# A change to a kernel

A Trainium2 kernel in raw Bass. Each change is traced through the code before it is run; then its result is given, and at the end why.

## The inputs

From the reference program:

~~~python
D_MODEL = 1024
BATCH = 1
SEQ = 512
DEPTH = 2
GRID_W = 64
CTX_LEN = 256
HEAD_DIM = 64
D_MIX = D_MODEL
D_MLSTM = D_MIX // 2
D_NA = D_MIX - D_MLSTM
H_MLSTM = D_MLSTM // HEAD_DIM
H_NA = D_NA // HEAD_DIM
N_GATE = 4 * H_MLSTM
D_IN = 4 * D_MLSTM + 3 * D_NA + N_GATE
MLSTM_CHUNK = 64
NA_ROWS_MAX = 8
NA_COLS = 16
D_FF = 4 * D_MODEL
N_MOD = 6
ROPE_BASE = 10000.0
EPS = 1e-6
F_BIAS_LO = 3.0
F_BIAS_HI = 6.0
N_A_LAYERS = DEPTH // 2
N_B_LAYERS = DEPTH - N_A_LAYERS
LRU_WIDTH = D_MODEL
LRU_BLOCKS = 8
LRU_BLOCK_W = LRU_WIDTH // LRU_BLOCKS
CONV_WIDTH = 4
LRU_C = 8.0
HEAD_DIM_2 = 128
Q_HEADS = D_MODEL // HEAD_DIM_2
KV_HEADS = 2
Q_PER_KV = Q_HEADS // KV_HEADS
DILATION_GROUPS = ((128, 1), (512, 4), (2048, 16))
N_GROUPS = len(DILATION_GROUPS)
ATT_BLOCK = 128
ROPE_DIM = HEAD_DIM_2 // 4
ROPE_THETA = 500000.0
FFN_HIDDEN = -(-8 * D_MODEL // (3 * 256)) * 256
NEG_INF = -1e30
_drawn_inputs = setup_inputs
def setup_inputs(seed=0):
    out = dict(first_inputs(seed))
    for name, value in second_inputs(seed + 1).items():
        if name != "x":
            out[name + "_2"] = value
    return out
def setup_inputs(seed=0):
    import zlib
    import numpy as np
    out = dict(_drawn_inputs(seed))
    spreads = {}
    factors = {'norm1_g': 4.801,
     'mlstm_norm_g': 8.0,
     'rpb': 8.0,
     'norm2_g': 3.442,
     'a_gate_a_b_2': 8.0,
     'a_gate_x_b_2': 8.0,
     'kv_norm_2': 5.385,
     'k_norm_2': 8.0,
     'b_norm_2': 8.0,
     'b_q_norm_2': 8.0,
     'b_ffn_norm_2': 7.402}
    for name, (base, spread) in spreads.items():
        noise = np.random.default_rng([zlib.crc32(name.encode()), seed]).standard_normal(out[name].shape)
        drawn = base * np.exp(spread * noise) if base else spread * noise
        out[name] = jnp.asarray(drawn.astype(out[name].dtype))
    for name, factor in factors.items():
        out[name] = (out[name] * factor).astype(out[name].dtype)
    return out
~~~

## The kernel

This version passes the check below. Parts that the changes do not touch are left out, as marked.

~~~python
from contextlib import ExitStack
from dataclasses import dataclass
import numpy as np
import concourse.bass as bass
from concourse import mybir
F32 = mybir.dt.float32
I32 = mybir.dt.int32
ALU = mybir.AluOpType
ACT = mybir.ActivationFunctionType
AX_X = mybir.AxisListType.X
P = 128
D = 1024
DT = D // P
SEQ, CTX = 512, 256
TOK = CTX + SEQ
CT, XT, TT = CTX // P, SEQ // P, TOK // P
DEPTH = 2
HD = 64
# ... lines 19 to 21 left out
ROWS, COLS, WIN = 8, 64, 16
# ... lines 23 to 34 left out
RING = 3
MOD_RING = 3
MOD_TILES = 48
MOD_FIRST = 16
SLOT = 8 * 256
VEC = {}
def _place_vectors():
    at = 0
# ... lines 43 to 46 left out
        VEC[name] = (at, n)
        at += n
    return at
NVEC = _place_vectors()
CON = {"ident": 0, "perm": 128, "cos": 256, "sin": 768, "colmask": 1280, "sign2": 1408, "invf": 1440, "tri": 1441}
NCON = 1697
# ... lines 53 to 92 left out
class Walk:
    def __init__(self):
        self.slot = self.unit = self.fast = 0
    def arrived(self):
# ... lines 97 to 101 left out
class Own:
# ... lines 103 to 107 left out
    def wait(self):
        if self.n:
            self.eng.wait_ge(self.sem, self.n)
def build(nc, xin, wall, wada, cvec, wgate, wlru, vec, bgate, con, mask2, rpb, pos, out, negd):
    with ExitStack() as ctx:
# ... lines 113 to 118 left out
        X_ = sb("X", DT * TOK)
        H_ = sb("H", DT * TOK)
        ring = sb("ring", RING * SLOT)
        B_ = sb("big", 24832)
        S_ = sb("scratch", 4864)
        con_s = sb("con", NCON)
        ones = sb("ones", 32)
        wx = sb("wx", 2 * TOK)
        vec_s = sb("vec", NVEC)
        bg = sb("bg", DEPTH)
        mods = [sb(f"mod{l}", 48 * 2) for l in range(DEPTH)]
        a1 = [sb(f"a1_{l}", 16) for l in range(DEPTH)]
        a2 = [sb(f"a2_{l}", 16) for l in range(DEPTH)]
        g_sq = sb("g_sq", 16)
        half_b = sb("half_b", 16)
        sums = sb("mod_sums", 48 * 2)
# ... lines 135 to 137 left out
        small = sb("small", 512)
# ... lines 139 to 142 left out
        psum = ctx.enter_context(nc.psum_tensor("psum", [P, 8 * 512], F32))
        X = X_[:].rearrange("p (k t) -> p k t", k=DT)
        H = H_[:].rearrange("p (k t) -> p k t", k=DT)
# ... lines 146 to 153 left out
        def bank(b, n=512, parts=P):
            return psum[0:parts, b * 512:b * 512 + n]
        def v(name, k=0, n=1):
            return vec_s[:, VEC[name][0] + k:VEC[name][0] + k + n]
# ... lines 158 to 167 left out
        VM = region(12288, TT, NH, HD + 1)
        OM = region(15408, TT, 512)
        VN = region(18480, TT, 512)
        HS = region(21552, 4, TT, P)
# ... lines 172 to 188 left out
        ROT = [B_[0:ROPE2, 16384 + 512 * i:16896 + 512 * i] for i in range(3)]
        GB = [B_[:, 20504 + 512 * b:21016 + 512 * b] for b in range(2)]
        HKP = region(18432, DT, SEQ)
        Y2 = region(18432, DIL, D)
        M2 = B_[:, 22528:22528 + NMASK2]
        WB = [a.rearrange("p (i d t) -> p i d t", i=2, d=2) for a in
              (S_[:, 1792:3328], S_[:, 3328:4864], B_[:, 18480:20016], B_[:, 20016:21552])]
        QW = [a.rearrange("p (d t) -> p d t", d=2) for a in (wx[:, 0:768], wx[:, 768:1536], S_[:, 0:768], S_[:, 768:1536])]
        VW = S_[:, 0:1560].rearrange("p (t i w) -> p t i w", t=TT, i=2)
# ... lines 198 to 203 stand in the diff
        cb_sig = S_[:, 0:2 * D]
        wg = S_[:, 3840:4864]
        bias_b = [S_[:, b * 1024:(b + 1) * 1024] for b in range(4)]
        Ssb = [S_[:, 1792 + b * 768:1792 + (b + 1) * 768] for b in range(2)]
        PTs = [S_[:, 3328 + b * 768:3328 + (b + 1) * 768] for b in range(2)]
        T2 = [S_[:, b * 512:(b + 1) * 512] for b in range(4)]
        KSQ = [S_[:, 2816 + b * 512:3328 + b * 512] for b in range(4)] + [S_[:, 0:512], B_[:, 24320:24832]]
        QSQ = [B_[:, 18432 + b * 512:18944 + b * 512] for b in range(8)]
        arrived = [sem(f"slot_arrived{r}") for r in range(RING)]
        half_done = sem("half_done")
        acc_free = [sem(f"acc_free{p}") for p in range(2)]
        consts_in = sem("consts_in")
        x_in = [sem(f"x_in{g}") for g in range(4)]
        bias_in = [sem(f"bias_in{b}") for b in range(4)]
        wg_in = sem("wg_in")
# ... lines 219 to 221 left out
        first_in = [sem(f"first_in{g}") for g in range(4)]
        mod_in = [[sem(f"mod_in{q}_{r}") for r in range((MOD_RING, 4)[q])] for q in range(2)]
        mod_used = sem("mod_used")
        cb_in = sem("cb_in")
        opening_acts = sem("opening_acts")
        sq_done = sem("sq_done")
        sums_made = sem("sums_made")
# ... lines 229 to 233 left out
        rstd_ready = sem("rstd_ready")
        scaled_done = sem("scaled_done")
        h_ready = sem("h_ready")
        gates_mm = sem("gates_mm")
# ... lines 238 to 246 left out
        ones_set = sem("ones_set")
# ... lines 248 to 305 left out
        lam_abs = sem("lam_abs")
# ... lines 307 to 370 left out
        sq_sum = [S_[:, 384 * a:384 * (a + 1)] for a in range(2)]
# ... lines 372 to 376 left out
        CHUNKS = [range(TT), range(CT, TT)]
        LAYER_UNITS, LAYER_SLOTS = 32, 50
        NA_FIRST, KEYS_TURN, STATES, UNITS_FROM = 14, (35, 36, 37), (38, 39, 41, 42), 44
# ... lines 380 to 388 stand in the diff
        def rotated(r):
            return KM[:, r, CTX:TOK] if r < 4 else QM[:, r - 4, CTX:TOK]
        def unit_parts(l, u):
            tl = chunk_group(l, u % 2)
            return u // 2, tl, len(tl) * P, tl[0] * P
# ... lines 394 to 434 left out
            return (2, 5)[f // 2], f % 2
        NA0 = [0, len(na_units(0)), len(na_units(0)) + len(na_units(1))]
        NORMS = [True, True, True] + [False] * 5
# ... lines 438 to 451 stand in the diff
                    h = 2 * p + i
                    sp.dma_start(WB[u % 4][:, i, :, 0:n], negd[0:2, h:h + 1, t0:t0 + n].rearrange("d o t -> o d t")
                                 .to_broadcast([P, 2, n])).then_inc(w_in[u % 4], 16)
            def load_query_weights(l, u):
                p, tl, n, t0 = unit_parts(l, u)
                for i in range(2):
                    h = 2 * p + i
                    sp.dma_start(QW[u % 4][64 * i:64 * i + 64, :, 0:n], negd[2:4, h:h + 1, t0:t0 + n].rearrange("d o t -> o d t")
                                 .to_broadcast([64, 2, n])).then_inc(qw_in[u % 4], 16)
            def recurrence_loads(l, s):
                if s == 5:
                    sp.wait_ge(gate_e, l + 1)
                    for i in range(2):
                        sp.dma_start(negd[2 * i:2 * i + 2].rearrange("d r t -> (d r) t"), rows[i]).then_inc(rows_out, 16)
                elif s == 12:
                    sp.wait_ge(rows_out, 32 * (l + 1))
                    sp.wait_ge(nO, NA0[l + 1])
# ... lines 469 to 474 left out
                elif s == 13:
                    sp.wait_ge(delta_done, 4 * l + 4)
                    load_query_weights(l, 2)
                    load_query_weights(l, 3)
                elif s == 14:
                    for u in range(4, 8):
                        sp.wait_ge(pv_done, 8 * l + u - 3)
# ... lines 482 to 484 left out
            for n in range(N_SLOTS):
                r = n % RING
                if n >= RING:
                    if n - RING in FAST:
                        sp.wait_ge(prod[4], FAST[n - RING] + 1)
# ... lines 490 to 495 stand in the diff
                    for i in range(mod_at, min(mod_at + (4 if n == 21 else 2), MOD_TILES)):
                        if i >= 4:
                            sp.wait_ge(mod_used, MOD_TILES - MOD_FIRST + i - 3)
                        sp.dma_start(mod_ring[1][i % 4], wada[MOD_TILES + i]).then_inc(mod_in[1][i % 4], 16)
                        mod_at = i + 1
            assert mod_at == MOD_TILES
            for p in range(2):
                sp.wait_ge(acc_free[p], N_UNITS // 2)
            sp.wait_ge(c21_done, N_FAST)
            sp.dma_start(out, X[:, :, CTX:TOK]).then_inc(out_done, 16)
            sp.wait_ge(out_done, 16)
        @block.tensor
        def _(pe):
            w = Walk()
            def slot_cols(r, k, c, n):
                at = r * SLOT + k * 256 + c
                return ring[:, at:at + n]
            def wait_slot():
                r, n = w.arrived()
                pe.wait_ge(arrived[r], n)
# ... lines 516 to 523 left out
            def project(rhs_x, rhs_c=None, normed=None, after=None, middle=None):
                r = wait_slot()
                for f in range(2):
                    wait_acc()
                    for k in range(8):
                        if normed is not None and f == 0:
                            pe.wait_ge(h_ready, normed + k + 1)
                        mm = pe.matmul(acc(w.unit), slot_cols(r, k, f * P, P), rhs_x(k), start=k == 0, stop=k == 7)
                        if k == (3 if rhs_c is None else 5) and middle is not None:
                            middle(f)
                    if rhs_c is not None:
                        wait_ctx()
                        for k in range(8):
                            mm = pe.matmul(acc_ctx(w.unit), slot_cols(r, k, f * P, P), rhs_c(k), start=k == 0, stop=k == 7)
                    mm.then_inc(half_done, 1)
                    w.unit += 1
                    if after is not None:
                        after(f)
                w.slot += 1
            def fast_stage(st, y_ready=None, between=lambda x, i: None):
# ... lines 544 to 546 left out
                def product(x, i, b, cols, rhs, start, ready=None):
# ... lines 548 to 550 left out
                    for k in range(kt):
# ... lines 552 to 555 left out
                        mm = pe.matmul(fast_bank(st, q, b), lhsT, rhs(k), start=start and k == 0, stop=k == kt - 1,
                                       skip_group_check=True)
# ... lines 558 to 626 left out
            def project_tokens(lhs, with_ctx, after=None, middle=None):
                r = wait_slot()
                for f in range(2):
# ... lines 630 to 641 left out
                    mm.then_inc(half_done, 1)
                    w.unit += 1
                    if after is not None:
                        after(f)
                w.slot += 1
            def norm(n):
                tl = tiles(NORMS[n])
                def column(t, squares, first):
# ... lines 650 to 661 stand in the diff
                            column(t + 8, sq_sum2[a][:, j * P:(j + 1) * P], False)
                    pe.wait_ge(last_squared, n)
                    for t, a, j in sum_tiles(n):
                        if a == 0:
                            mm = column(t, sq_part[0][:, j * P:(j + 1) * P], False)
                            if n == 4:
                                mm = column(t + 8, sq_part[2][:, j * P:(j + 1) * P], False)
                mm.then_inc(ssq_ready, 1)
                pe.wait_ge(diag_done, n + 1)
                for r in range(2 if n == 4 else 1):
                    for t in tl:
                        b, at = (5, t * P) if t < CT else (4 + r, (t - CT) * P)
                        c = 6 + t + 46 * r
                        mm = pe.matmul(psum[:, b * 512 + at:b * 512 + at + P], small[:, c:c + 1].to_broadcast([P, P]), ident,
                                       start=True, stop=True)
                mm.then_inc(rstd_ready, 1)
            def x_of(buf):
                return lambda k: buf[:, k, CTX:TOK]
            def c_of(buf):
                return lambda k: buf[:, k, 0:CTX]
            def gates(l):
                pe.wait_ge(wg_in, 16 * (l + 1))
                for k in range(8):
                    lhsT = wg[:, k * P:(k + 1) * P]
# ... lines 686 to 691 stand in the diff
                    for t in range(TT):
                        pe.transpose(psum[:, b * 512 + t * 64:b * 512 + (t + 1) * 64], src[:, t * P:(t + 1) * P],
                                     ident[0:64, 0:64])
                for p in range(4):
                    for d in range(2):
                        at, r = 3 * 512 + 384 + (2 * p + d) * TT, 32 * d + 2 * p
                        for i in range(2):
                            mm = pe.matmul(psum[64 * i:64 * i + 64, at:at + TT], ident[0:64, r + i:r + i + 1].to_broadcast([64, 64]),
                                           small[0:64, 108:114], start=True, stop=True, skip_group_check=True)
                mm.then_inc(gates_T, 1)
            def rope(l, r):
# ... lines 703 to 707 left out
                pe.matmul(bank(7), perm, rotated(r), start=True, stop=True).then_inc(rope_mm, 1)
# ... lines 709 to 752 left out
            def unit_scores(l, u):
                p, tl, _, _ = unit_parts(l, u)
# ... lines 755 to 765 left out
            def unit_outputs(l, u):
                p, tl, _, _ = unit_parts(l, u)
# ... lines 768 to 994 left out
            def turn_y(srcs, with_ctx, ready=None):
                for i, src in enumerate(srcs):
# ... lines 997 to 999 left out
                    for t in [*range(CT, TT), *(range(CT) if with_ctx else [])]:
                        if t == 0:
                            wait_ctx()
                        to = acc_ctx(w.unit)[:, t * P:(t + 1) * P] if t < CT else acc(w.unit)[:, (t - CT) * P:(t - CT + 1) * P]
                        mm = pe.transpose(to, src(t), ident)
# ... lines 1005 to 1016 stand in the diff
                        mixer_point(l, 4 * s + 2 * f + 1)
                    if s in (8, 9, 12, 13):
# ... lines 1019 to 1025 stand in the diff
                       lambda i: pe.wait_ge(hs_ready, 2 * l + i // 2 + 1))
                for p in range(2):
                    pe.wait_ge(acc_free[p], w.unit // 2)
                pe.wait_ge(num_read, 8 * l + 8)
                pe.wait_ge(nY, NA0[l + 1])
                fast_stage(Y[l], lambda h, k: None)
                norm(2 * l + 1)
# ... lines 1033 to 1043 left out
            for s in range(8):
                project(xq, normed=32 if s == 0 else None,
                        after=lambda f, s=s: lru_gates(2 * s + f - 1) if 1 <= 2 * s + f <= DT else None)
# ... lines 1047 to 1082 left out
            for s in range(3):
                if s == 1:
                    pe.wait_ge(h_ready, 8 * 8)
                project(xq if s == 0 else lambda k: HKP[:, k, :], normed=48 if s == 0 else None,
                        after=sums_between(0) if s == 2 else None)
# ... lines 1088 to 1112 left out
        def _(act):
# ... lines 1114 to 1116 left out
            def copy_unit(dst, scale, with_ctx, columns):
# ... lines 1118 to 1120 left out
                to, src = dst[:, CTX:TOK], acc(w.unit)
                if columns:
                    to, src = by_column(to), by_row(src)
# ... lines 1124 to 1190 left out
            def std(n):
                act.wait_ge(ssq_ready, n + 1)
                t = 0 if NORMS[n] else CT
                act.activation(small[:, t:TT], psum[:, 3072 + t:3072 + TT], ACT.Sqrt, bias=eps_t[:, 0:1],
                               scale=1.0 / D).then_inc(std_done, 1)
                if n == 4:
                    act.wait_ge(std2_in, 1)
                    act.activation(small[:, 64 + t:64 + TT], small[:, 58 + t:58 + TT], ACT.Sqrt, bias=eps_t[:, 0:1],
                                   scale=1.0 / D).then_inc(std_done, 1)
# ... lines 1200 to 1210 left out
            def na_exps(l, u):
                units, u0 = na_units(l), NA0[l]
                p, q = units[u]
                for i in range(2):
# ... lines 1215 to 1218 left out
                    for t in range(CT if q == "c" else 1):
                        x = SX[u % 2][:, i, t * CTX:(t + 1) * CTX] if q == "c" else SX[u % 2][:, i, :]
                        c = 4 * (u % 2) + 2 * i + t
                        ins = act.activation(x, x, ACT.Exp, bias=small[:, 192 + c:193 + c], scale=-1.0,
# ... lines 1223 to 1230 left out
            def na_out(l, u):
# ... lines 1232 to 1234 left out
                src = psum[:, 3584 + 256 * (u % 2):3840 + 256 * (u % 2)]
# ... lines 1236 to 1240 left out
                for at, n, c in NA_COLUMNS[q]:
                    ins = act.activation(y[:, :, c:c + n // ROWS], by_column(src[:, at:at + n]), ACT.Copy)
# ... lines 1243 to 1247 left out
            def ln_root(l, g):
                n = 4 * len(CHUNKS[l])
                act.wait_ge(ln_var, 2 * l + g + 1)
                act.activation(small[:, 144 + n * g:144 + n * (g + 1)], small[:, 96 + n * g:96 + n * (g + 1)], ACT.Sqrt,
                               bias=eps_t[:, 0:1], scale=1.0 / HD).then_inc(ln_std, 1)
# ... lines 1253 to 1257 left out
            def key_copy(l, r):
# ... lines 1259 to 1261 left out
                if r == 2 and l == 0:
                    act.wait_ge(mod_used, MOD_TILES - MOD_FIRST)
                act.activation(KT[:, 2 * r:2 * r + 2, :], psum[:, 1536:2560].rearrange("p (t c) -> p t c", t=2), ACT.Copy)\
                   .then_inc(kv_copied, 1)
            def unit_exps(l, u):
                p, tl, _, _ = unit_parts(l, u)
                act.wait_ge(w_tri, 8 * l + u + 1)
                for i in range(2):
                    for n, t in enumerate(tl):
                        for d in range(2):
                            x, c = WB[u % 4][:, i, d, n * P:(n + 1) * P], t * 64 + 32 * d + 2 * p + i
                            ins = act.activation(x, x, ACT.Exp, bias=aT[:, c:c + 1])
                    ins.then_inc(w_exp, 1)
            def gate_columns(l):
# ... lines 1276 to 1279 left out
                act.activation(wsT[:], bank(7, TT * 64), ACT.Copy).then_inc(gates_Ts, 1)
            def gate_rows(l):
                act.wait_ge(gates_mm, l + 1)
                for g in range(2):
                    at = slice(64 * g, 64 * g + 64)
                    act.activation(rows[g][:, CTX:TOK], bank(4)[at, :], ACT.Identity, bias=bg[at, l:l + 1])
                    ins = act.activation(rows[g][:, 0:CTX], bank(5, CTX)[at, :], ACT.Identity, bias=bg[at, l:l + 1])
                ins.then_inc(gates_copied, 1)
                act.wait_ge(gate_abs, l + 1)
                act.activation(rows[3], rows[2], ACT.Exp, scale=-1.0).then_inc(gate_exp, 1)
            def gate_exps(l):
# ... lines 1291 to 1293 left out
                act.activation(rows[2], rows[2], ACT.Exp)
                act.activation(small[0:64, 108:114], small[0:64, 108:114], ACT.Exp).then_inc(gate_e, 1)
            def mixer_point(l, pt):
                k, n, u = pt - NA_FIRST, len(na_units(l)), pt - UNITS_FROM + 1
                if pt in (11, 12):
                    value_copy(l, pt - 11, 0)
                    value_copy(l, pt - 11, 1)
                if pt == 12:
# ... lines 1302 to 1307 stand in the diff
                    value_copy(l, (pt - 19) // 2, 0)
                if k % 2 == 0 and 4 <= k <= n + 2:
                    na_out(l, k - 4)
# ... lines 1311 to 1325 left out
            def dilated_attention():
# ... lines 1327 to 1331 left out
                def turned(u):
# ... lines 1333 to 1335 left out
                    act.activation(PTs[u % 2][:, 0:512], bank(4), ACT.Copy).then_inc(aPTs, 1)
# ... lines 1337 to 1346 left out
            def turned_y(n0, n, scale, with_ctx, dst):
                for i in range(n):
                    act.wait_ge(yT_ready, n0 + i + 1)
                    if with_ctx:
                        act.activation(H[:, i, 0:CTX], acc_ctx(w.unit), ACT.Copy, scale=scale(i))
# ... lines 1352 to 1365 stand in the diff
                for p in range(2):
                    if l:
# ... lines 1368 to 1376 stand in the diff
                for s in range(14):
                    for f in range(2):
                        mixer_point(l, 4 * s + 2 * f)
                        if l == 0 and s == 10 and f == 0:
                            act.wait_ge(mod_used, MOD_TILES - MOD_FIRST)
                        if s in (8, 9, 12, 13):
                            def dst(t, n, s=s):
# ... lines 1384 to 1388 left out
                            copy_tokens(f, dst, ACT.Copy if s < 10 else ACT.Tanh, 1.0 if s < 10 else 0.5, ctx_on or s < 10)
                        else:
                            buf, at = ((QN, 0), (KN, 0), (VF, 0), (QN, 2), (KN, 2), (VF, 2), (KM, 0), (KM, 2), None, None,
                                       (QM, 0), (QM, 2))[s]
                            query = s in (0, 3, 10, 11)
# ... lines 1394 to 1400 stand in the diff
                std(2 * l + 1)
                shifts(2 * l + 1, 24)
                fast_stage(MLP[l])
            act.dma_start(LW.rearrange("p k g c -> p (k g c)"), wlru).then_inc(lru_w_in, 16)
            std(4)
            def lru_tile(i):
# ... lines 1407 to 1409 left out
                act.activation(LU[:, i, :], bank(b + 1), ACT.Tanh, bias=half_b[:, 8 + i:9 + i], scale=0.5).then_inc(lru_sig, 1)
# ... lines 1411 to 1415 left out
                act.activation(T2[i % 4], LA[:, i, :], ACT.Tanh, bias=back, scale=back).then_inc(lru_exp, 1)
# ... lines 1417 to 1420 left out
            def gelu_tanh(i):
                act.wait_ge(gelu_in, i + 1)
                act.activation(GB[i % 2], GB[i % 2], ACT.Tanh, scale=GELU_C).then_inc(gelu_sig, 1)
            for u in range(2 * DT):
                half(u % 2)
                src = acc(w.unit)
# ... lines 1427 to 1430 left out
                else:
# ... lines 1432 to 1435 left out
                    act.activation(GB[i % 2], src, ACT.Square, scale=0.044715 ** 0.5).then_inc(acc_free[w.unit % 2], 1)
# ... lines 1437 to 1451 left out
            def head_tile(i, f):
                half(f)
                act.activation(K2[:, i, :], acc(w.unit), ACT.Copy, scale=v("k_norm", i // 2)).then_inc(head_copied, 1)
# ... lines 1455 to 1497 left out
        def _(dve):
# ... lines 1499 to 1505 left out
            def step(ins):
                own(ins)
                own.wait()
            def log_sigmoid(dst, x, e, t, z2, p):
                step(dve.tensor_scalar(t, e, 2.0, None, ALU.add))
                step(dve.reciprocal(t, t))
                step(dve.tensor_tensor(e, e, t, ALU.mult))
                step(dve.tensor_tensor(z2, e, e, ALU.mult))
                step(dve.tensor_scalar(p, z2, 1.0 / 17, None, ALU.mult))
                for odd in (15, 13, 11, 9, 7, 5, 3):
                    step(dve.scalar_tensor_tensor(p, p, 1.0 / odd, z2, ALU.add, ALU.mult))
                step(dve.scalar_tensor_tensor(p, p, 1.0, e, ALU.add, ALU.mult))
                step(dve.tensor_scalar(t, x, 0.0, None, ALU.min))
                step(dve.scalar_tensor_tensor(dst, p, -2.0, t, ALU.mult, ALU.add))
            def mod_tile(w_tile, r, junk):
                if own.n > 1:
                    dve.wait_ge(dve_own, own.n - 1)
                for j, out in ((0, junk), (1, w_tile)):
                    own(dve.scalar_tensor_tensor(out, w_tile, 1.0, cb[:, j * D:(j + 1) * D], ALU.mult,
                                                 ALU.mult, accum_out=sums[:, 2 * r + j:2 * r + j + 1]))
# ... lines 1526 to 1532 left out
            def read_modulation(l, r0, r1):
                own.wait()
                m = mods[l][:].rearrange("p (r j) -> p r j", j=2)
                step(dve.tensor_tensor(m[:, r0:r1, :], sums[:].rearrange("p (r j) -> p r j", j=2)[:, r0:r1, :],
                                       v(f"b_ada{l}", r0, r1 - r0).unsqueeze(2).to_broadcast([P, r1 - r0, 2]), ALU.add))
                for a, row, g in ((a1[l], 8, f"norm1_{l}"), (a2[l], 32, f"norm2_{l}")):
                    if r0 <= row < r1:
                        step(dve.scalar_tensor_tensor(a[:].rearrange("p (r j) -> p r j", j=2), m[:, row:row + 8, :], 1.0,
                                                      v(g, 0, 8).unsqueeze(2).to_broadcast([P, 8, 2]), ALU.add, ALU.mult))
# ... lines 1542 to 1555 left out
            def norm(n, gain):
                if n:
                    inverse(n)
                dve.wait_ge(rstd_ready, n + 1)
                for k in range(DT):
                    if n < 4:
                        a = gain
                        if NORMS[n]:
                            dve.scalar_tensor_tensor(H[:, k, 0:CTX], X[:, k, 0:CTX], a[:, 2 * k + 1:2 * k + 2],
                                                     bank(5, CTX), ALU.mult, ALU.mult)
                        dve.scalar_tensor_tensor(H[:, k, CTX:TOK], X[:, k, CTX:TOK], a[:, 2 * k:2 * k + 1], bank(4),
                                                 ALU.mult, ALU.mult).then_inc(scaled_done, 1)
                    else:
                        g = g_sq[:, 8 + k:9 + k] if n == 4 else v(gain, k)
                        dve.scalar_tensor_tensor(H[:, k, CTX:TOK], X[:, k, CTX:TOK], g, bank(4), ALU.mult, ALU.mult)\
                           .then_inc(h_ready, 1)
                if n == 4:
                    own(dve.tensor_copy(rstd_s[:], bank(5)))
                    dve.wait_ge(h_ready, 40)
# ... lines 1575 to 1973 left out
            def dilated_attention():
                def scores(u):
# ... lines 1976 to 1984 left out
                    for i in (1, 2):
                        a = 344 + (i * 8 + h) * 4 + q
                        c0 = 128 + i * P
                        ins = dve.scalar_tensor_tensor(x[:, c0:c0 + P], psum[:, s + c0:s + c0 + P], small[:, a:a + 1],
# ... lines 1989 to 1991 left out
                    ins.then_inc(aRead, 1)
                    own.wait()
# ... lines 1994 to 1999 left out
                def finish(u):
# ... lines 2001 to 2006 left out
                    dve.tensor_scalar(Y2[:, q, h * P:(h + 1) * P], bank(6 + c, P), r, None, ALU.mult).then_inc(aY, 1)
                for u in range(len(ATTN)):
# ... lines 2009 to 2011 left out
                    if u == 3:
                        query_scales(3, 296, 312)
                    if u == 14:
# ... lines 2015 to 2049 stand in the diff
                    mixer_point(l, pt)
                    if ctx_on and pt == 37:
                        read_modulation(0, MOD_FIRST, MOD_TILES)
                ln_scale(l, 1)
# ... lines 2054 to 2072 left out
            def lru_input(i):
# ... lines 2074 to 2076 left out
                dve.scalar_tensor_tensor(XC[:, i, :], LA[:, i, :], 1.0, T2[i % 4], ALU.add, ALU.mult).then_inc(lru_v, 1)
            def gelu_cube(i):
                dve.wait_ge(acc_free[i % 2], (w.unit + DT + i) // 2 + 1)
                dve.scalar_tensor_tensor(GB[i % 2], GB[i % 2], 1.0, GT[:, i, :], ALU.add, ALU.mult).then_inc(gelu_in, 1)
# ... lines 2081 to 2084 left out
            def gated(i):
                dve.wait_ge(gelu_sig, i + 1)
                dve.scalar_tensor_tensor(GT[:, i, :], GB[i % 2], 1.0, GT[:, i, :], ALU.add, ALU.mult).then_inc(gelu_done, 1)
                dve.wait_ge(gelu_done, i + 1)
                own.wait()
# ... lines 2090 to 2103 left out
                    own(dve.scalar_tensor_tensor(x, x, v("final_g", u - 1), rstd_s[:], ALU.mult, ALU.mult))
# ... lines 2105 to 2113 left out
            for k in range(DT):
                dve.scalar_tensor_tensor(phases(HKP[:, k, :]), by_phase(X[:, k, CTX:TOK]), v("kv_norm", k),
                                         by_phase(bank(4)), ALU.mult, ALU.mult).then_inc(h_ready, 1)
            def rotate(i):
# ... lines 2118 to 2123 left out
                dve.tensor_tensor(x, x, t, ALU.add).then_inc(q_roped, 1)
# ... lines 2125 to 2129 left out
            def scale_key(i):
                dve.wait_ge(k_bc, i + 1)
                dve.wait_ge(q_roped, i + 1)
                dve.tensor_tensor(K2[:, i, :], K2[:, i, :], bank(4 + i % 2), ALU.mult).then_inc(k_normed, 1)
            for i in range(4):
                rotate(i)
            dve.wait_ge(half_done, 2 * (w.slot - w.fast + 4))
# ... lines 2137 to 2161 left out
            fast_stage(YB)
            norm(7, "b_ffn")
            mix_hidden_input(SW1)
            fast_stage(SW1)
# ... lines 2166 to 2172 stand in the diff
                    pool.wait_ge(mod_used, used)
                pool.dma_start(mod_ring[q][i % size], wada[tile]).then_inc(mod_in[q][i % size], 16)
            mixes = 0
            def mix_weights(st, after=lambda x: None):
                nonlocal mixes
                for x, (kind, g, s) in enumerate(st.slots()):
                    q, slot = st.q0 + x, st.slot0 + x
                    r, kt = slot % RING, st.k_half(kind, g)
# ... lines 2181 to 2183 left out
                    pool.wait_ge(arrived[r], 16 * (slot // RING + 1))
# ... lines 2185 to 2188 left out
                    if x == 1 and kind == "in":
                        pool.wait_ge(h_ready, st.h0 + DT)
                    if st.kind == "relu" and kind == "out" and s == 1:
                        pool.wait_ge(hid_mid, st.pairs(g))
                    pool.tensor_tensor(s1, a21, a22, ALU.add).then_inc(combo_own, 1)
                    pool.tensor_tensor(s3, a11, a21, ALU.subtract)
                    pool.wait_ge(combo_own, mixes + 1)
                    pool.tensor_tensor(s2, s1, a11, ALU.subtract).then_inc(combo_own, 1)
                    pool.wait_ge(combo_own, mixes + 2)
# ... lines 2198 to 2206 stand in the diff
                    b = bias_b[h % 4].rearrange("p (c r) -> p c r", r=ROWS)
                    pool.tensor_tensor(b, b, colmask.unsqueeze(2).to_broadcast([P, P, ROWS]), ALU.add)\
                        .then_inc(bias_ready, 1)
                def weigh_values(p):
# ... lines 2211 to 2216 left out
                    for d in range(2):
                        ins = pool.tensor_tensor(VW[:, :, :, 65 * d:65 * d + 65], VM[:, :, 2 * p:2 * p + 2, :],
                                                 ws[:, :, d, 2 * p:2 * p + 2].unsqueeze(3).to_broadcast([P, TT, 2, HD + 1]), ALU.mult)
                    ins.then_inc(vw_ready, 1)
                def add_triangles(u):
                    p, tl, n, t0 = unit_parts(l, u)
                    pool.wait_ge(w_in[u % 4], loaded(l, u))
                    for d in range(2):
                        x = WB[u % 4][:, :, d, 0:n].rearrange("p i (t c) -> p i t c", c=P)
                        ins = pool.tensor_tensor(x, x, tri[d].unsqueeze(1).unsqueeze(1).to_broadcast([P, 2, len(tl), P]), ALU.add)
                    ins.then_inc(w_tri, 1)
# ... lines 2228 to 2288 left out
def _constants():
    con = np.zeros((P, NCON), np.float32)
# ... lines 2291 to 2307 left out
    con[m, 1408] = np.where(first, -1.0, 1.0)
# ... lines 2309 to 2331 left out
    wada = f["w_ada"].reshape(DEPTH, D, MOD_TILES, P).transpose(0, 2, 3, 1).reshape(DEPTH * MOD_TILES, P, D)
    wgate = np.zeros((P, DEPTH, 8, 2, 64), np.float32)
    bgate = np.zeros((2, 64, DEPTH), np.float32)
# ... lines 2335 to 2372 left out
    vec = np.zeros((P, NVEC), np.float32)
    for name, (at, n) in VEC.items():
        vec[:, at:at + n] = vecs[name].reshape(n, P).T
    con, mask2 = _constants()
# ... lines 2377 to 2404 left out
~~~

## The check

Each version is built for the chip and then run in the instruction-level simulator with its race detector on. The run must end, and the outputs must be finite and agree with the reference within bounds. A version can fail by a data race, a semaphore race, a deadlock, NaN or inf, wrong values, a read of memory that it has not written, or a refusal by the build. The simulator fills memory that was never written with NaN and refuses most reads of bytes that still belong to an earlier tile. The race detector takes semaphore waits and drains, with what follows from them, as order. Queue order serves between TensorE's matmuls and transposes, except in the row-tile case below; on another engine it does not order a compute instruction's write after an earlier compute instruction's read, whatever the distance. It also counts as data races, when nothing orders them, two engines on one PSUM bank and 32-partition quadrant, reads included; two matmuls from different row tiles of one tiling mode into one bank and quadrant; and two Pool instructions in which different Q7 cores both read or both write the same 16 partitions, the cores being counted from each operand's start partition. A wait on an engine's compute instruction covers its earlier compute instructions. Most reads of SBUF or PSUM bytes last written under another tensor's name are refused, padding included.

## Change 1, to the kernel above

~~~diff
--- before.py
+++ after.py
@@ -198,6 +198,7 @@
         CS = region(9216, 4, 10, HD + 1)
         wsT = num_b
         first_tiles = [B_[:, t * D:(t + 1) * D] for t in range(MOD_FIRST)]
+        rstd_all = S_[:, 1024:1024 + TOK]
         mod_ring = [[B_[:, r * D:(r + 1) * D] for r in range(MOD_RING)],
                     [B_[:, 18432 + r * D:18432 + (r + 1) * D] for r in range(4)]]
         mod_junk = [B_[:, 15408:16432], B_[:, 23600:24624]]
@@ -380,9 +381,13 @@
         def block_unit(l, slot, f):
             u = LAYER_UNITS * l + 2 * slot + f
             return u % 2, u // 2 + 1
+        FIRST_UNITS = 4
         def acc(u, n=512):
-            return bank(u % 2, n)
+            return bank((0, 1, 3, 7)[u] if u < FIRST_UNITS else u % 2, n)
         def acc_ctx(u):
+            if u < FIRST_UNITS:
+                at = (2, 6)[u // 2] * 512 + u % 2 * CTX
+                return psum[:, at:at + CTX]
             return bank(2, CTX)
         def rotation(pt):
             return {27: 0, 29: 1, 31: 2, 33: 3, 42: 4, 44: 5, 46: 6, 48: 7}.get(pt)
@@ -438,14 +443,18 @@
         @block.sync
         def _(sp):
             sp.dma_start(cb[:], cvec.to_broadcast([P, 2 * D])).then_inc(cb_in, 16)
-            for dst, src in ((con_s[:], con), (vec_s[:], vec), (bg[:], bgate)):
-                sp.dma_start(dst, src).then_inc(consts_in, 16)
+            sp.dma_start(vec_s[:], vec).then_inc(cb_in, 16)
+            sp.dma_start(bg[:], bgate).then_inc(consts_in, 16)
             sp.dma_start(pos_s[0:ROPE2, :], pos.to_broadcast([ROPE2, SEQ])).then_inc(consts_in, 16)
-            sp.wait_ge(first_in[0], 16)
             for g in range(4):
                 at = slice(2 * g * TOK, 2 * (g + 1) * TOK)
                 sp.dma_start(X_[:, at], xin[:, at]).then_inc(x_in[g], 16)
-            sp.wait_ge(first_in[2], 16)
+            def first_modulation(k):
+                sp.dma_start(B_[:, 2 * k * D:2 * (k + 1) * D].rearrange("p (t c) -> p t c", c=D),
+                             wada[k:k + 9:8].rearrange("t p c -> p t c")).then_inc(first_in[k // 2], 16)
+            first_modulation(0)
+            sp.dma_start(con_s[:], con).then_inc(consts_in, 16)
+            first_modulation(1)
             def load_weights(l, u):
                 p, tl, n, t0 = unit_parts(l, u)
                 for i in range(2):
@@ -490,6 +499,9 @@
                     else:
                         sp.wait_ge(half_done, 2 * (n - RING - sum(f < n - RING for f in FAST)) + 2)
                 sp.dma_start(ring[:, r * SLOT:(r + 1) * SLOT], wall[n]).then_inc(arrived[r], 16)
+                if n == 1:
+                    for k in range(2, DT):
+                        first_modulation(k)
                 if n < DEPTH * LAYER_SLOTS:
                     recurrence_loads(n // LAYER_SLOTS, n % LAYER_SLOTS)
                 if 20 < n < 20 + 25:
@@ -650,12 +662,11 @@
                     c = 6 * 512 + t
                     return pe.matmul(psum[:, c:c + 1], squares, ones[:, 0:1], start=first, stop=True, skip_group_check=True)
                 if n == 0:
-                    for k in range(DT):
-                        pe.wait_ge(sq_done, k + 1)
-                        for t in tl:
-                            mm = column(t, H[:, k, t * P:(t + 1) * P], k == 0 and t == tl[0])
+                    pe.wait_ge(sums_made, 1)
+                    for t in tl:
+                        mm = column(t, H[:, 0, t * P:(t + 1) * P], t == tl[0])
                 else:
-                    pe.wait_ge(sums_made, n)
+                    pe.wait_ge(sums_made, n + 1)
                     for i, (t, a, j) in enumerate(sum_tiles(n)):
                         column(t, sq_sum[a][:, j * P:(j + 1) * P], i == 0)
                         if n == 4:
@@ -686,6 +697,26 @@
                     pe.matmul(bank(4), lhsT, H[:, k, CTX:TOK], start=(k == 0), stop=(k == 7))
                     mm = pe.matmul(bank(5, CTX), lhsT, H[:, k, 0:CTX], start=(k == 0), stop=(k == 7))
                 mm.then_inc(gates_mm, 1)
+            def first_units():
+                for n in range(2):
+                    pe.wait_ge(arrived[n], 16)
+                pe.wait_ge(wg_in, 16)
+                for k in range(DT):
+                    pe.wait_ge(h_ready, k + 1)
+                    for n in range(2):
+                        for f in range(2):
+                            pe.matmul(acc_ctx(2 * n + f), slot_cols(n, k, f * P, P), H[:, k, 0:CTX], start=k == 0 and f == 0,
+                                      stop=k == 7, skip_group_check=True)
+                        for f in range(2):
+                            mm = pe.matmul(acc(2 * n + f), slot_cols(n, k, f * P, P), H[:, k, CTX:TOK], start=k == 0, stop=k == 7)
+                            if k == 7:
+                                mm.then_inc(half_done, 1)
+                    lhsT = wg[:, k * P:(k + 1) * P]
+                    pe.matmul(bank(4), lhsT, H[:, k, CTX:TOK], start=k == 0, stop=k == 7)
+                    mm = pe.matmul(bank(5, CTX), lhsT, H[:, k, 0:CTX], start=k == 0, stop=k == 7)
+                mm.then_inc(gates_mm, 1)
+                w.slot += 2
+                w.unit += FIRST_UNITS
             def gates_turn(l):
                 pe.wait_ge(gate_e, l + 1)
                 for b, src in ((4, rows[4]), (3, rows[5]), (7, rows[2])):
@@ -1005,12 +1036,14 @@
                     mm.then_inc(yT_ready, 1)
                     w.unit += 1
             pe.wait_ge(ones_set, 1)
-            pe.wait_ge(consts_in, 64)
+            pe.wait_ge(consts_in, 48)
             for l in range(DEPTH):
                 ctx_on = l == 0
                 norm(2 * l)
                 xq, cq = x_of(H), c_of(H)
-                for s in range(14):
+                if l == 0:
+                    first_units()
+                for s in range(0 if l else 2, 14):
                     def middle(f, s=s):
                         mixer_point(l, 4 * s + 2 * f)
                     def after(f, s=s):
@@ -1019,7 +1052,7 @@
                         project_tokens(lambda k, t: H[:, k, t * P:(t + 1) * P], ctx_on or s < 10, after, middle)
                     else:
                         need_c = ctx_on or s not in (0, 3, 10, 11)
-                        project(xq, cq if need_c else None, 16 * l if s == 0 else None, after, middle)
+                        project(xq, cq if need_c else None, 16 if s == 0 else None, after, middle)
                     if s == 0:
                         gates(l)
                 turn_y([lambda t, i=i: HS[:, i, t, :] for i in range(4)], ctx_on,
@@ -1302,6 +1335,9 @@
                     gate_exps(l)
                 if pt == 13:
                     gate_columns(l)
+                    if l:
+                        act.wait_ge(lam_abs, 1)
+                        act.activation(small[:, 464:472], small[:, 448:456], ACT.Exp, scale=-1.0).then_inc(opening_acts, 1)
                     for h in (1, 2, 3):
                         load_bias(l, h)
                 if pt in (23, 25):
@@ -1352,14 +1388,8 @@
                     o, src = dst(i, acc(w.unit))
                     act.activation(o, src, ACT.Copy, scale=scale(i)).then_inc(acc_free[w.unit % 2], 1)
                     w.unit += 1
-            act.wait_ge(cb_in, 16)
-            for g in range(4):
-                act.dma_start(B_[:, g * 4 * D:(g + 1) * 4 * D].rearrange("p (t k) -> p t k", k=D),
-                              wada[4 * g:4 * g + 4].rearrange("t p k -> p t k")).then_inc(first_in[g], 16)
+            act.wait_ge(cb_in, 32)
             act.activation(cb_sig, cb[:], ACT.Sigmoid).then_inc(opening_acts, 1)
-            act.wait_ge(consts_in, 64)
-            act.wait_ge(lam_abs, 1)
-            act.activation(small[:, 464:472], small[:, 448:456], ACT.Exp, scale=-1.0).then_inc(opening_acts, 1)
             act.wait_ge(ones_set, 1)
             for l in range(DEPTH):
                 ctx_on = l == 0
@@ -1368,9 +1398,10 @@
                         act.wait_ge(acc_free[p], w.unit // 2)
                 if l:
                     act.wait_ge(c21_done, w.fast)
-                act.dma_start(wg, wgate[:, l * 1024:(l + 1) * 1024]).then_inc(wg_in, 16)
                 if l == 0:
                     squares()
+                    act.wait_ge(consts_in, 48)
+                act.dma_start(wg, wgate[:, l * 1024:(l + 1) * 1024]).then_inc(wg_in, 16)
                 std(2 * l)
                 shifts(2 * l, 0)
                 load_bias(l, 0)
@@ -1394,7 +1425,7 @@
                             copy_unit(buf[:, at + f, :], HD ** -0.5 if query else 1.0, ctx_on or not query, s < 6)
                         mixer_point(l, 4 * s + 2 * f + 1)
                     w.slot += 1
-                    if s == 0:
+                    if s == (0 if l else 1):
                         gate_rows(l)
                 turned_y(4 * l, 4, lambda i: v(f"mnorm{l}", i), ctx_on, lambda i, s: (H[:, i, CTX:TOK], s))
                 fast_stage(Y[l])
@@ -2015,35 +2046,58 @@
                         query_scales(4, 312, 320)
                 for u in (len(ATTN) - 2, len(ATTN) - 1):
                     finish(u)
+            def recurrence_decay():
+                lam = v("lam", 0, 8)
+                dve.scalar_tensor_tensor(small[:, 448:456], lam, -1.0, lam, ALU.mult, ALU.max).then_inc(lam_abs, 1)
+                dve.wait_ge(opening_acts, 2)
+                log_sigmoid(small[:, 440:448], lam, small[:, 464:472], small[:, 472:480], small[:, 480:488], small[:, 488:496])
+                step(dve.tensor_scalar(small[:, 440:448], small[:, 440:448], 4.0, None, ALU.mult))
+                for b, name in ((0, "ga_b"), (8, "gx_b")):
+                    step(dve.tensor_scalar(half_b[:, b:b + 8], v(name, 0, 8), 0.5, None, ALU.mult))
+                step(dve.tensor_scalar(small[:, 456:464], small[:, 440:448], -1.0, None, ALU.mult))
+                step(dve.tensor_tensor(g_sq[:, 0:8], v("final_g", 0, 8), v("final_g", 0, 8), ALU.mult))
+                step(dve.tensor_tensor(g_sq[:, 8:16], v("final_g", 0, 8), v("a_norm", 0, 8), ALU.mult))
             step(dve.memset(eps_t[:], EPS))
             dve.memset(ones[:], 1.0).then_inc(ones_set, 1)
-            dve.wait_ge(consts_in, 64)
-            lam = v("lam", 0, 8)
-            dve.scalar_tensor_tensor(small[:, 448:456], lam, -1.0, lam, ALU.mult, ALU.max).then_inc(lam_abs, 1)
-            dve.wait_ge(opening_acts, 2)
-            log_sigmoid(small[:, 440:448], lam, small[:, 464:472], small[:, 472:480], small[:, 480:488], small[:, 488:496])
-            step(dve.tensor_scalar(small[:, 440:448], small[:, 440:448], 4.0, None, ALU.mult))
-            for b, name in ((0, "ga_b"), (8, "gx_b")):
-                step(dve.tensor_scalar(half_b[:, b:b + 8], v(name, 0, 8), 0.5, None, ALU.mult))
-            step(dve.tensor_scalar(small[:, 456:464], small[:, 440:448], -1.0, None, ALU.mult))
-            dve.wait_ge(ones_set, 1)
-            step(dve.tensor_tensor(g_sq[:, 0:8], v("final_g", 0, 8), v("final_g", 0, 8), ALU.mult))
-            step(dve.tensor_tensor(g_sq[:, 8:16], v("final_g", 0, 8), v("a_norm", 0, 8), ALU.mult))
             dve.wait_ge(opening_acts, 1)
             step(dve.tensor_tensor(cb[:], cb[:], cb_sig, ALU.mult))
-            for t in range(MOD_FIRST):
-                if t % 4 == 0:
-                    dve.wait_ge(first_in[t // 4], 16)
-                if t == 12:
+            for k in range(1, DT):
+                dve.wait_ge(sq_done, k + 1)
+                ins = dve.tensor_tensor(H[:, 0, :], H[:, 0, :], H[:, k, :], ALU.add)
+                if k < DT - 1:
+                    step(ins)
+            ins.then_inc(sums_made, 1)
+            def first_feature(k):
+                if k % 2 == 0:
+                    dve.wait_ge(first_in[k // 2], 32)
+                mod_tile(first_tiles[2 * k + 1], DT + k, mod_junk[1])
+                mod_tile(first_tiles[2 * k], k, mod_junk[1])
+                if k == 0:
+                    dve.wait_ge(consts_in, 48)
                     inverse(0)
-                mod_tile(first_tiles[t], t, psum[:, 0:D])
-            read_modulation(0, 0, MOD_FIRST)
+                    dve.wait_ge(rstd_ready, 1)
+                    own(dve.tensor_copy(rstd_all, psum[:, 2048:2048 + TOK]))
+                own.wait()
+                m, a = (x.rearrange("p (r j) -> p r j", j=2) for x in (mods[0][:], a1[0][:]))
+                bias = vec_s[:, VEC["b_ada0"][0] + k:VEC["b_ada0"][0] + k + 9:8].unsqueeze(2).to_broadcast([P, 2, 2])
+                step(dve.tensor_tensor(m[:, k:k + 9:8, :], sums[:].rearrange("p (r j) -> p r j", j=2)[:, k:k + 9:8, :], bias, ALU.add))
+                step(dve.scalar_tensor_tensor(a[:, k:k + 1, :], m[:, DT + k:DT + k + 1, :], 1.0,
+                                              v("norm1_0", k).unsqueeze(2).to_broadcast([P, 1, 2]), ALU.add, ALU.mult))
+                dve.scalar_tensor_tensor(H[:, k, 0:CTX], X[:, k, 0:CTX], a1[0][:, 2 * k + 1:2 * k + 2], rstd_all[:, SEQ:TOK],
+                                         ALU.mult, ALU.mult)
+                dve.scalar_tensor_tensor(H[:, k, CTX:TOK], X[:, k, CTX:TOK], a1[0][:, 2 * k:2 * k + 1], rstd_all[:, 0:SEQ],
+                                         ALU.mult, ALU.mult).then_inc(scaled_done, 1)
+            for k in range(DT):
+                first_feature(k)
             for l in range(DEPTH):
                 ctx_on = l == 0
-                norm(2 * l, a1[l])
                 if ctx_on:
                     ring_tiles(0, 0, 6, mod_junk[0])
+                else:
+                    norm(2 * l, a1[l])
                 gates(l)
+                if l:
+                    recurrence_decay()
                 if ctx_on:
                     ring_tiles(0, 6, 4, mod_junk[0])
                 for pt in range(NA_FIRST, 56):
@@ -2166,7 +2220,7 @@
             assert (w.slot, w.unit, w.fast) == (N_SLOTS, N_UNITS, N_FAST), (w.slot, w.unit, w.fast)
         @block.gpsimd
         def _(pool):
-            pool.wait_ge(consts_in, 64)
+            pool.wait_ge(consts_in, 48)
             def load_mod(q, i, tile, used):
                 size = len(mod_ring[q])
                 if used > 0:
@@ -2198,9 +2252,7 @@
                     pool.tensor_tensor(s4, a12, s2, ALU.subtract).then_inc(combos_ready, 1)
                     mixes += 2
                     after(x)
-            for g in range(4):
-                pool.wait_ge(first_in[g], 16)
-            pool.wait_ge(scaled_done, 1)
+            pool.wait_ge(scaled_done, 6)
             for l in range(DEPTH):
                 def add_mask(h):
                     pool.wait_ge(bias_in[h % 4], 16 * (l * NH // 4 + h // 4 + 1))
~~~

### Trace

1. Hunks.
- H1: new `rstd_all = S_[:, 1024:1792]`.
- H2: `acc(u)` for u<4 gives banks 0, 1, 3, 7; `acc_ctx(u)` gives halves of banks 2 and 6.
- H3 (sync): `vec` moves to `cb_in`; `con` is loaded later; the `first_in` waits go; `first_modulation(k)` loads `wada[k]`, `wada[k+8]` into `B_`.
- H4: `first_modulation(2..7)` after ring slot 1.
- H5: PE `norm(0)` sums `H[:, 0]` after `sums_made` 1; later norms wait n+1.
- H6: `first_units` on banks 0 to 7.
- H7, H8: `consts_in` 48; layer 0 starts at s=2; `normed` is 16.
- H9: ACT's decay Exp moves to layer 1, pt 13.
- H10: ACT's opening loses its DMAs and its waits on `consts_in` and `lam_abs`.
- H11: the `wg` DMA follows `squares()`.
- H12: `gate_rows(0)` after s=1.
- H13 (DVE): `recurrence_decay`, the sum of squares, `first_feature`.
- H14, H15 (Pool): `consts_in` 48; `scaled_done` 6 replaces the `first_in` waits.

2. Counts. `cb_in` gets 2 DMAs, 32, and ACT waits 32. `consts_in` gets `bg`, `pos`, `con`, 48, and all four waits are 48. `first_in[g]` gets k=2g and 2g+1, 32, and DVE waits 32 at even k. All are full totals. `sums_made` gains one increment, matched by `n + 1`. `normed`: layer 1, s=0 has 16 before and after.

3. Tile indices. k=0: `wada[0:9:8]` is tiles 0 and 8, into `first_tiles[0]` and `[1]`. k=7: `wada[7:16:8]` is 7 and 15, into `B_` columns 14336 to 16384. `mod_tile(first_tiles[2k+1], DT + k)` and `mod_tile(first_tiles[2k], k)` match. `m[:, k:k + 9:8]` reads exactly those `sums` rows after `own.wait()`. `a[:, k]` is (scale+1)·gain as in `read_modulation`. `vec_s` reaches DVE through `opening_acts` 1, which follows `cb_in` 32.

4. `rstd_all`. `psum[:, 2048:2816]` is bank 4 (512 x tokens) and half of bank 5 (ctx), so `[0:SEQ]` and `[SEQ:TOK]` are right; a trn2 engine read may span banks. Does the write clash with `cb_sig` (`S_` 0 to 2048)? ACT's write precedes `opening_acts` 1, and DVE's read sits in `step(...)`. PE rewrites banks 4 and 5 only after `h_ready` 1, which follows `scaled_done` 1, which follows the copy and `own.wait()`. `bias_b[1]` (1024 to 2048) loads at pt 13, after `shifts(0)`. That closes.

5. Writes over the squares. DVE writes `H[:, k]` after its own adds read it; `step` on later instructions covers them. PE's read of `H[:, 0]` precedes `rstd_ready` 1, waited in `first_feature(0)` before the write of `H[:, 0]`. The wait `sq_done` k+1 covers tile 0's square too. Consecutive adds are stepped; the last is covered by the waits inside `mod_tile` and by `rstd_ready`.

6. PSUM groups in `first_units`. Units 0 and 1 share bank 2 (columns 0 to 255, 256 to 511); units 2 and 3 share bank 6. `start=k == 0 and f == 0` starts only the first matmul. The Trainium skill, PSUM — Partial Sum Buffer, gives this as a working idiom for disjoint columns: f=1 finds its bits clear and overwrites, k=1 onward adds. Bank 6 held the sums that `std(0)` read; that read precedes `diag_done` and `rstd_ready`. DVE's junk no longer goes to banks 0 and 1.

7. Evacuation against bank sharing. At k=7 PE writes both halves of bank 2, then `acc(0)` increments `half_done` to 1, so ACT's read of bank 2 meets no pending write. n=1 writes bank 6, then banks 3 and 7, giving 3 and 4. Unit 4 rewrites bank 0 and bank 2 columns 0 to 255 while ACT may still read unit 1's half of bank 2. `wait_ctx` and `wait_acc` are left out. With the old single `bank(2, CTX)`, `wait_ctx` had to wait for the previous unit's copy, here unit 3, and a wait on an ACT instruction covers the copies of units 0 to 2. Banks 3, 6 and 7 are reused in `gates_turn` after `gate_e`, which ACT raises after those copies.

8. Dropped hooks. `first_units` omits PE's `mixer_point(0, 0..7)` and `gates(0)`; the gate matmuls are included, with one `gates_mm` increment. PE's `mixer_point` is left out; the printed point tables start at 11 or later. Sync's ring wait for slot 3 is `half_done` 2, reached after all of slot 0's reads; slot 4 waits 4. Both hold.

9. Deadlock at the opening? Sync's first blocking wait is at n=3, after all eight modulation loads. PE waits `wg_in` 16; ACT issues that DMA after `squares()` and `consts_in` 48, neither needing PE. DVE's `first_feature` needs `rstd_ready`, given before `first_units`. `h_ready` comes from `shifts`, left out, fed by `scaled_done`. `gate_rows(0)` after s=1 needs only `first_units`. No cycle.

10. Deadlock in layer 1? DVE runs `gates(1)`, increments `lam_abs`, then waits `opening_acts` 2. ACT reaches pt 13 after `gate_exps` (pt 12, fed by `gates(1)`) and `gate_columns(1)`, which needs `gates_T` from PE after `gate_e`. ACT's and PE's points before 13 include `value_copy` at 11 and 12, whose waits are left out. DVE's mixer points start at `NA_FIRST` 14, so points up to 13 come before any work DVE would do after the block. Apart from `recurrence_decay` itself and ACT's Exp at pt 13, `small[:, 440:496]`, `half_b` and `g_sq` are read only after the layer loop on printed lines: `g_sq` in `norm(4)`, `half_b` in `lru_tile`, behind `h_ready`, which DVE raises later. DVE reads 464 to 472 after `opening_acts` 2.

11. Pool's `scaled_done` 6. `load_mod(0, ...)` overwrites `B_` 0 to 3072, that is `first_tiles[0..2]`, last used in k=0 and k=1; `scaled_done` 6 ends k=5 and covers those reads, and `first_in[0]` through DVE's wait. Pool's other early writes into `B_`, if there are any, are left out. The printed Pool work in `add_mask` and `add_triangles` waits `bias_in` or `w_in`, which come later. This is the open point: earlier, `scaled_done` 1 covered all sixteen tiles; now k=6 and 7 are uncovered.

12. `mod_junk[1]` is `B_` 23600 to 24624, clear of `first_tiles` and of `mod_ring[1]` (18432 to 22528). Repeated writes are spaced by the `dve_own` wait in `mod_tile`: it waits for all but the last instruction, which covers the previous junk write. `wg` (3840 to 4864) is apart from `cb_sig` and `rstd_all`. `ones` is read by PE after `ones_set`; DVE's dropped `ones_set` wait guarded nothing printed. DVE's use of `con_s` follows `consts_in` 48 at k=0.

13. Weighing. No printed line shows a fault: counts agree, banks are ordered, no cycle forms. The riskiest new printed access is PE's write to banks 4 and 5 against DVE's copy into `rstd_all`, closed by `pe.wait_ge(h_ready, k + 1)`. The remaining exposure is a data race from Pool's weaker wait or from `wait_ctx`, both in lines left out. The forecast is a pass.

Verdict before the run: it passes the check (chance of passing: 66 in 100).

### Result

The version passed the check. It also gave the right result on a Trainium2 chip.

## Why change 1 passed

A near version failed with a data race:

~~~text
PsumBankConflict: PSUM bank conflict (core 0): Activation READ(psum) and the earlier PE WRITE(psum) both use PSUM bank 2, partitions 0-31, and nothing orders them: the earlier instruction is PE instruction #86 and engine Activation is only synchronized with PE instructions through #84.
Prior Instruction I-753 :  PE Matmult out=[dt.float32@psum_set+1280:[[4096, 128], [1, 256]]] in=[dt.float32@H_set+5376:[[6144, 128], [1, 256]], dt.float32@ring_set+1920:[[6144, 128], [1, 128]]] start_tensor_calc=False stop_tensor_calc=True tile_size=(128, 128) tile_position=(0, 0)  update:S[half_done]++1
[cut]
~~~

From that version to this one:

~~~diff
--- before.py
+++ after.py
@@ -704,11 +704,12 @@
                 for k in range(DT):
                     pe.wait_ge(h_ready, k + 1)
-                    for u in range(FIRST_UNITS):
-                        lhsT = slot_cols(u // 2, k, u % 2 * P, P)
-                        pe.matmul(acc(u), lhsT, H[:, k, CTX:TOK], start=k == 0, stop=k == 7)
-                        mm = pe.matmul(acc_ctx(u), lhsT, H[:, k, 0:CTX], start=k == 0 and u % 2 == 0, stop=k == 7,
-                                       skip_group_check=True)
-                        if k == 7:
-                            mm.then_inc(half_done, 1)
+                    for n in range(2):
+                        for f in range(2):
+                            pe.matmul(acc_ctx(2 * n + f), slot_cols(n, k, f * P, P), H[:, k, 0:CTX], start=k == 0 and f == 0,
+                                      stop=k == 7, skip_group_check=True)
+                        for f in range(2):
+                            mm = pe.matmul(acc(2 * n + f), slot_cols(n, k, f * P, P), H[:, k, CTX:TOK], start=k == 0, stop=k == 7)
+                            if k == 7:
+                                mm.then_inc(half_done, 1)
                     lhsT = wg[:, k * P:(k + 1) * P]
                     pe.matmul(bank(4), lhsT, H[:, k, CTX:TOK], start=k == 0, stop=k == 7)
~~~

The most fragile place is PSUM bank 2 in `first_units`. `acc_ctx(u)` puts units 0 and 1 in the two 256-column halves of bank 2, and units 2 and 3 in bank 6. The check's statement and the Trainium skill, PSUM — Partial Sum Buffer, give the same rule: two engines on one bank and quadrant collide even at disjoint columns, so the guard goes by bank.

The near version looped `for u in range(FIRST_UNITS)` and raised `half_done` after each unit's own context matmul. At k=7 the first increment came after unit 0's write, while unit 1's write was still to come. The message names that write: `out=psum_set+1280` (1024 + 256, bank 2's upper half), instruction #86, with Activation synchronized only through #84, likely unit 0's context matmul. The Activation read is likely unit 0's copy of the lower half.

This version issues both `acc_ctx(2 * n + f)` matmuls first and puts `then_inc(half_done, 1)` on the `acc(2 * n + f)` matmuls that follow. Matmuls complete in program order, so `half_done` 1 covers both halves of bank 2, and 3 covers bank 6. `start=k == 0 and f == 0` keeps the second group from clearing the first group's bits. The chip run gave the right result as well.

The trace in hindsight. Step 7 decided it, and its ordering of bank 2 is what the near version lacked. Step 1's "`vec` moves to `cb_in`" and the counts 32, 48 and 32 of step 2 recount correctly. Two statements in steps 7 and 9 are false, though neither changes the forecast. Step 7 says that bank 6 is reused in `gates_turn`, but the printed `gates_turn` writes only banks 4, 3 and 7. Step 9 says that `gate_rows(0)` needs only `first_units`, but the printed `gate_rows` also has `act.wait_ge(gate_abs, l + 1)`. Steps 5, 7, 8, 9, 10 and 11 rested partly on left-out lines: `squares()`, `wait_ctx`, PE's `mixer_point`, `shifts`, `value_copy` and Pool's early writes; step 7's reading of `wait_ctx` was a guess. The pass settles for the race detector both open doubts: Pool's `scaled_done` 6 against tiles k=6 and 7, and unit 4's reuse of bank 2. The closing step ranked banks 4 and 5 as riskiest; the near run points to bank 2.

To carry over. When a change packs two accumulation groups into halves of one PSUM bank on the same quadrants, and PE does not wait for the first reader before it writes the other half, check that the wait releasing the first reader covers the last write to either half, for instance through an increment on that write or on a matmul issued after it.
